# A change to a kernel

A Trainium2 kernel in raw Bass. Each change is traced through the code before it is run; then its result is given, and at the end why.

## The inputs

From the reference program:

~~~python
D_MODEL = 1024
BATCH = 1
SEQ = 256
DEPTH = 1
HEAD_DIM = 64
GRID_W = 64
NA_HEADS = 8
NA_KH_MAX = 8
NA_KW = 16
NA_QCB = NA_KW
NA_SPAN = 2 * NA_KW
SW_HEADS = 8
SW_KV_HEADS = 2
SW_WINDOW = 128
SW_BLOCK = 128
T5_BUCKETS = 32
T5_MAX_DIST = 128
FFN_HIDDEN = -(-8 * D_MODEL // (3 * 256)) * 256
A_W = NA_HEADS * HEAD_DIM
B_QW = SW_HEADS * HEAD_DIM
B_KVW = SW_KV_HEADS * HEAD_DIM
IN_WIDTHS = [A_W, A_W, A_W, B_QW, B_KVW, B_KVW, D_MODEL, D_MODEL]
IN_WIDTH = sum(IN_WIDTHS)
IN_SPLITS = list(np.cumsum(IN_WIDTHS)[:-1])
RMS_EPS = 1e-6
NEG_INF = -1e30
CHUNK = 64
MIX_WIDTH = D_MODEL
RET_WIDTH = MIX_WIDTH // 2
RWKV_WIDTH = MIX_WIDTH - RET_WIDTH
RET_HEADS = 4
RET_HEAD_DIM = RET_WIDTH // RET_HEADS
RWKV_HEAD_DIM = 64
RWKV_HEADS = RWKV_WIDTH // RWKV_HEAD_DIM
DECAY_LORA = 64
AAA_LORA = 64
GATE_LORA = 128
RWKV_COLS = 3 * RWKV_WIDTH + DECAY_LORA + AAA_LORA + GATE_LORA
IN_COLS = 4 * RET_WIDTH + RWKV_COLS
N_GROUPS = 4
EXPERTS_PER_GROUP = 8
TOP_K = 2
def setup_inputs(seed=0):
    out = dict(first_inputs(seed))
    for name, value in second_inputs(seed + 1).items():
        if name != "x":
            out[name + "_2"] = value
    return out
def setup_inputs(seed=0):
    import zlib
    import numpy as np
    out = dict(_drawn_inputs(seed))
    spreads = {}
    factors = {'q_norm_a': 3.502,
     'k_norm_a': 3.23,
     'q_norm_b': 4.144,
     'k_norm_b': 4.974,
     'sink_b': 6.514,
     't5_table': 3.097,
     'ret_gn_gain_2': 3.738,
     'rwkv_k_k_2': 3.939,
     'rwkv_gn_gain_2': 7.001,
     'norm2_gain_2': 2.877,
     'b_route_group_2': 8.0,
     'b_route_expert_2': 3.577,
     'final_norm_gain_2': 2.852}
    for name, (base, spread) in spreads.items():
        noise = np.random.default_rng([zlib.crc32(name.encode()), seed]).standard_normal(out[name].shape)
        drawn = base * np.exp(spread * noise) if base else spread * noise
        out[name] = __import__('jax').numpy.asarray(drawn.astype(out[name].dtype))
    for name, factor in factors.items():
        out[name] = (out[name] * factor).astype(out[name].dtype)
    return out
~~~

## The kernel

This version passes the check below. Parts that the changes do not touch are left out, as marked.

~~~python
from contextlib import ExitStack
import numpy as np
import concourse.bass as bass
from concourse import mybir
F32 = mybir.dt.float32
F32R = mybir.dt.float32r
I32 = mybir.dt.int32
ALU = mybir.AluOpType
ACT = mybir.ActivationFunctionType
AX = mybir.AxisListType.X
P = 128
T = 256
# ... lines 13 to 27 left out
RET_H, RET_D = 4, 128
# ... lines 29 to 33 left out
E = 32
EG = 4
CAP = 32
NG = E // EG
# ... lines 38 to 79 left out
def constants():
# ... lines 81 to 106 left out
    half = RET_D // 2
    inv = np.float32(10000.0) ** (-np.arange(half, dtype=np.float32) / np.float32(half))
# ... lines 109 to 120 left out
def t5_one_hot():
    rel = np.arange(-(T - 1), T + 1)
    half, exact = 16, 8
    n = np.abs(rel)
    large = exact + (np.log(np.maximum(n, 1) / exact) / np.log(128 / exact) * (half - exact)).astype(np.int32)
    bucket = (rel > 0) * half + np.where(n < exact, n, np.minimum(large, half - 1))
# ... lines 127 to 130 left out
def plan_fills():
# ... lines 132 to 181 left out
    for u in range(FFK // 2):
        for name in ("gate", "up"):
            if u == 0 and name == "up":
# ... lines 185 to 278 left out
def build(nc, A, out):
# ... lines 280 to 289 left out
    with ExitStack() as ctx:
        def sb(name, shape, dt=F32):
            return ctx.enter_context(nc.sbuf_tensor(name, shape, dt))
        def sem(name):
            return ctx.enter_context(nc.semaphore(name))
# ... lines 295 to 308 left out
        lora, gup, sig_g = (cst[:, slice(*HELD[n])] for n in ("lora", "gup", "gate"))
        tanh_w = cst[0:64, slice(*HELD["tanh"])]
# ... lines 311 to 319 left out
        def area(lay, name, *shape, of=None):
# ... lines 321 to 324 left out
            elif len(shape) == 3:
                v = v.rearrange("p (a b c) -> p a b c", a=shape[0], b=shape[1])
            elif len(shape) == 4:
# ... lines 328 to 391 left out
        quad = [piece(QUAD * n, EG, 4 * 512) for n in range(NQ)]
        quad = [[q[:, j] for j in range(EG)] for q in quad]
# ... lines 394 to 399 left out
        G, Gw = (area(LE, n, NT, EG, CAP, of=spent) for n in ("G", "Gw"))
# ... lines 401 to 407 left out
        GT_last = [GT_pair[j // 2].rearrange("p (j t q) -> p j t q", j=2, t=NT)[:, j % 2] for j in range(EG)]
# ... lines 409 to 418 left out
        def slot_of(place, j):
            lo = 2 * QUAD * place + SLOT * j
            return arena[:, lo:lo + SLOT]
# ... lines 422 to 439 left out
        e2, gp, w1, w2 = (rt[:, 598 + 2 * n:600 + 2 * n] for n in range(4))
# ... lines 441 to 454 left out
        gain3_in = sem("gain3_in")
        down0_filled = sem("down0_filled")
        gt_second_filled = sem("gt_second_filled")
        gt_second_ready = sem("gt_second_ready")
        quarters_ready = sem("quarters_ready")
        scatter_opened = sem("scatter_opened")
        first_in = [sem(f"first_in{n}") for n in range(2)]
        first_hi = sem("first_hi")
        first_lo = sem("first_lo")
        slot_in = [sem(f"slot_in{n}") for n in range(NSLOT)]
        down_read = sem("down_read")
        half_read = sem("half_read")
        hi_ready = sem("hi_ready")
        lo_ready = sem("lo_ready")
        feat_hi = sem("feat_hi")
        feat_lo = sem("feat_lo")
        hT_hi = sem("hT_hi")
        hT_lo = sem("hT_lo")
        filled = sem("psum_filled")
        emptied = {w: sem(f"psum_emptied_{w}") for w in ("act", "dve")}
        dve_step = sem("dve_step")
        act_step = sem("act_step")
        rms_ready = sem("rms_ready")
        var_ready = sem("var_ready")
        root_ready = sem("root_ready")
        eps_ready = sem("eps_ready")
        xn_ready = sem("xn_ready")
        diag_ready = sem("diag_ready")
        cross_copied = sem("cross_copied")
        gate_scaled = sem("gate_scaled")
        silu_done = sem("silu_done")
        h_scaled = sem("h_scaled")
        qk_ready = sem("qk_ready")
        max_ready = sem("max_ready")
        exp_ready = sem("exp_ready")
        gates_ready = sem("gates_ready")
        y_ready = sem("y_ready")
        lerp_ready = sem("lerp_ready")
        lora_act = sem("lora_act")
        keys_mixed = sem("keys_mixed")
        key_gate = sem("key_gate")
        sel_ready = sem("sel_ready")
        kk2_ready = sem("kk2_ready")
        kn_ready = sem("kn_ready")
        kn_first = sem("kn_first")
        scan_ready = sem("scan_ready")
        decay_ready = sem("decay_ready")
        rot_ready = sem("rot_ready")
        rw_ready = sem("rw_ready")
        x0_ready = sem("x0_ready")
        mixed_ready = sem("mixed_ready")
        group_ready = sem("group_ready")
        e2_ready = sem("e2_ready")
        route_ready = sem("route_ready")
        share_ready = sem("share_ready")
        share_step = sem("share_step")
        comb_ready = sem("comb_ready")
        count_ready = sem("count_ready")
        quad_in = [[sem(f"quad_in{n}_{k}") for k in range(4)] for n in range(NQ + 1)]
        quad_in.append([sem("x_place_in")])
        quad_in.append({j: sem(f"split_place_in{j}") for j in SPLIT})
        pieces_read = sem("pieces_read")
        onehot_ready = sem("onehot_ready")
        shares_ready = sem("shares_ready")
        at_copied = sem("at_copied")
        u_first = sem("u_first")
        y_first = sem("y_first")
        centre_ready = sem("centre_ready")
        merge_ready = sem("merge_ready")
        oh1_ready = sem("oh1_ready")
        gathered = sem("gathered")
        xg_ready = sem("xg_ready")
        silu_ready = sem("silu_ready")
        h_ready = sem("h_ready")
        gt_filled = sem("gt_filled")
        gt_ready = sem("gt_ready")
        last_in = [sem(f"last_in{k}") for k in range(3)]
        extra_in = sem("extra_in")
        ring_in = [[sem(f"ring_in{n}_{j}") for j in range(EG)] for n in range(2)]
        tail_square = sem("tail_square")
        tail_gained = sem("tail_gained")
        out_ready_act = sem("out_ready_act")
        hT_filled = sem("hT_filled")
        hT_ready = sem("hT_ready")
        d0_ready = sem("d0_ready")
        d1_ready = sem("d1_ready")
        scattered = sem("scattered")
        shifted = sem("shifted")
        factor_ready = sem("factor_ready")
        out_ready = sem("out_ready")
        out_done = sem("out_done")
        rpb = A["rpb"]
        RPB = rpb.shape[1]
        rpb_copies = nc.dram_tensor("rpb_copies", (8, GRID_W, RPB), F32, kind="Internal").ap()
        t5_copies = nc.dram_tensor("t5_copies", (8, P, REL), F32, kind="Internal").ap()
        def kxn(w, lo, n):
            return w[:, lo:lo + n].rearrange("(k p) n -> p k n", p=P)
        units, uname = [], {}
        def unit(name, *parts):
            uname[name] = len(units)
            units.append(parts)
        w_in, w_in2 = A["w_in"], A["w_in_2"]
        for u in range(9):
            lo = 512 * u if u < 4 else (2048 if u == 4 else NQKV + 512 * (u - 5))
            n = 256 if u == 4 else 512
            unit(("p1", u), (0, DK, n, kxn(w_in, lo, n)))
        unit(("br", 0), (0, 4, D, kxn(A["w_branch_a"], 0, D)))
        unit(("br", 1), (0, 4, D, kxn(A["w_branch_b"], 0, D)))
        for n in range(2):
            unit(("wo", n), (0, DK, 512, kxn(A["w_out"], 512 * n, 512)))
        for u in range(FFK // 2):
            unit(("ffn", u), (0, DK, 256, kxn(A["w_gate"], 256 * u, 256)),
                 (2048, DK, 256, kxn(A["w_up"], 256 * u, 256)))
        for u in range(-(-FFK // 4)):
            kn = min(4, FFK - 4 * u)
            unit(("down", u), (0, kn, D, A["w_down"][512 * u:512 * u + kn * P, :].rearrange("(k p) n -> p k n", p=P)))
        unit(("rw", 3), (0, DK, 256, kxn(w_in2, 2048 + 1536, 256)))
        for u in (1, 0, 2):
            unit(("rw", u), (0, DK, 512, kxn(w_in2, 2048 + 512 * u, 512)))
        for u in range(4):
            unit(("p2", u), (0, DK, 512, kxn(w_in2, 512 * u, 512)))
        unit(("wo2", 0), (0, DK, 512, kxn(A["w_out_2"], 0, 512)))
        unit(("wo2", 1), (0, DK, 256, kxn(A["w_out_2"], 512, 256)), (2048, DK, 256, kxn(A["w_out_2"], 768, 256)))
        loads_so_far, unit_level = [0] * NSLOT, []
        for n, parts in enumerate(units):
            loads_so_far[n % NSLOT] += 16 * len(parts)
            unit_level.append(loads_so_far[n % NSLOT])
        last_fill = {}
        for u in range(9):
            last_fill[("p1", u)] = ("p1", u, 0 if u == 4 else 1)
        for br in range(2):
            last_fill[("br", br)] = ("br", br, 1, 1)
        for n in range(2):
            last_fill[("wo", n)] = ("wo", n, 1)
            last_fill[("wo2", n)] = ("wo2", n, 1)
        for u in range(FFK // 2):
            last_fill[("ffn", u)] = ("up", u, 1)
        last_fill[("rw", 3)] = ("rw", 6)
        for u in range(3):
            last_fill[("rw", u)] = ("rw", 2 * u + 1)
        for u in range(4):
            last_fill[("p2", u)] = ("p2", u, 1)
        last_fill[("down", 5)] = ("down", 1, 1)
        names = list(uname)
        def wview(name, part=0, of=None):
            n = uname[name]
            off, k, w, _ = units[n][part]
            return piece((n % NSLOT) * SLOT + off, k, w, of=of)
        chunks, chunk_of, chunk_last = [], {}, []
        def chunk(name, c, view, hi, last):
            chunk_of[name, c] = len(chunks)
            chunks.append((name, view, hi))
            chunk_last.append(last)
        def cols256(name, c):
            return lambda of: wview(name, 0, of)[:, :, 256 * c:256 * c + 256]
        halved = []
        def halves(name, hi):
            for c in range(2):
                chunk(name, c, lambda of, c=c: wview(name, 0, of)[:, 4 * c:4 * c + 4, :], hi[c],
                      (*name, 1) if c else ("half", len(halved)))
# ... lines 615 to 631 left out
        for n in range(FFK):
            u, c = n // 2, n % 2
            chunk(("ffn", u), c, lambda of, u=u, c=c: wview(("ffn", u), c, of), ring[n % 4], (("gate", "up")[c], u, 1))
# ... lines 635 to 640 left out
            chunk(("rw", c // 2), c % 2, cols256(("rw", c // 2), c % 2), ring[n % 3], ("rw", c))
        turns = [ring[(n + len(RW_ORDER)) % 3] for n in range(8)]
        for u in range(3):
            halves(("p2", u), turns[2 * u:2 * u + 2])
        for c in range(2):
            chunk(("p2", 3), c, cols256(("p2", 3), c), turns[6 + c], ("p2", 3, c))
        for c in range(2):
            chunk(("wo2", 0), c, cols256(("wo2", 0), c), W_RING[c], ("wo2", 0, c))
        for c in range(2):
            chunk(("wo2", 1), c, lambda of, c=c: wview(("wo2", 1), c, of), W_RING[(2 + c) % 3], ("wo2", 1, c))
        before, taken = [], {}
        for g, (_, _, hi) in enumerate(chunks):
            before.append(taken.get(hi))
            taken[hi] = g
        def hi_view(g):
            _, view, hi = chunks[g]
            view, rounded, high = view(arena), view(ring_r), hi_r[hi]
            k, n = view.shape[1], view.shape[2]
            step = hi[1] - hi[0]
            if step == CHUNK // 2:
                return high[:].rearrange("p (k n) -> p k n", k=k), view, rounded
            high = high[:].rearrange("p (a r) -> p a r", a=2)[:, :, 0:CHUNK // 2].rearrange("p a (k n) -> p a k n", n=n)
            return [high] + [w.rearrange("p (a k) n -> p a k n", a=2) for w in (view, rounded)]
        def hi_cols(g, k, lo, n):
            _, view, hi = chunks[g]
            at_ = k * view(arena).shape[2] + lo
            at_ = hi[at_ // (CHUNK // 2)] - hi[0] + at_ % (CHUNK // 2)
            return hi_r[hi][:, at_:at_ + n]
        def lo_cols(g, k, lo, n):
            return chunks[g][1](ring_r)[:, k, lo:lo + n]
        def wait_chunk_read(eng, g):
            if chunk_last[g] and chunk_last[g][0] == "half":
                eng.wait_ge(half_read, chunk_last[g][1] + 1)
            elif chunk_last[g]:
                wait_filled(eng, *chunk_last[g])
            else:
                name, c = next(key for key, n in chunk_of.items() if n == g)
                eng.wait_ge(down_read, 2 * name[1] + c + 1)
        def wait_split(eng, g):
            eng.wait_ge(lo_ready, g + 1)
        def wait_filled(eng, *key):
            eng.wait_ge(filled, index[key] + 1)
        def wait_emptied(eng, *key):
            eng.wait_ge(emptied[who_of[key]], turn[key] + 1)
        def bank(*key):
            return psum[:, index[key] % 8, :]
        def bank_pair(*key):
            n = index[(*key, 0)] % 8
            assert index[(*key, 1)] % 8 == n + 1
            return psum[:, n:n + 2, :].rearrange("p f (s t) -> p f s t", s=2)
        class Steps:
            def __init__(self, eng, s):
                self.eng, self.sem, self.n, self.drains = eng, s, 0, 0
            def link(self, ins):
                ins.then_inc(self.sem, 1)
                self.n += 1
                self.eng.wait_ge(self.sem, self.n)
            def empty_pair(self, who, ins, *key):
                for n in range(2):
                    assert who_of[(*key, n)] == who and turn[(*key, n)] == self.drains
                    self.drains += 1
                ins.then_inc(emptied[who], 2)
                self.eng.wait_ge(emptied[who], self.drains)
            def empty(self, who, ins, *key):
                assert who_of[key] == who and turn[key] == self.drains, (key, turn[key], self.drains)
                self.drains += 1
                ins.then_inc(emptied[who], 1)
                self.eng.wait_ge(emptied[who], self.drains)
        PARAMS_IN = 16
        ROWS_IN = 16 * 2
        LATER_IN = 16 * 5
        block = ctx.enter_context(nc.Block())
        moe_w = {"gate": A["w_gate_2"], "up": A["w_up_2"], "down": A["w_down_2"]}
        QUADS_PER_GROUP = 6
        ALLQ = NG * QUADS_PER_GROUP
        SPACED = ((2, 0), (2, 1), (2, 2), (NQ, 0), (NQ, 1), (3, 3), (3, 2))
# ... lines 717 to 723 stand in the diff
            return [quad[at][i][:, 512 * n:512 * n + 512] for n in range(4)] if (at, i) in SPACED else [quad[at][i]]
        def ring_level(r, pair, s, j):
            place = s % 2
            in_pair = pair * (16 * SETS // 2)
            if isinstance(r, int):
                return in_pair + 16 * ((s - 1) // 2 if place else (s - 2) // 2)
            return r * ROUND_IN + in_pair + (RING_END[place][j] - ROUND_IN + 16 * (s // 2 + 1))
        GATHERS = ((6, (0, 1)), (5, (2, 3)), (7, (4, 5, 6, 7)))
        GATHERED_AT = ((0, 0), (0, 2), (1, 0))
        def bc(ap, n):
            return ap.unsqueeze(len(ap.shape)).to_broadcast([*ap.shape, n])
        @block.sync
        def _(sp):
            for t in range(NT):
                nc.sync.dma_start(x[:, t, :], A["x"][t * P:(t + 1) * P, :]).then_inc(x_in[t], 16)
            for n, parts in enumerate(units):
                if n >= NSLOT:
                    old = names[n - NSLOT]
                    if old in last_fill:
                        wait_filled(sp, *last_fill[old])
                    else:
                        sp.wait_ge(down_read, 2 * old[1] + 2)
                if n == 0:
                    off, k, w, src = parts[0]
                    for ks, landed in ((slice(0, 2), first_in[0]), (slice(2, 4), first_in[1]), (slice(4, 8), slot_in[0])):
                        nc.sync.dma_start(piece(off, k, w)[:, ks, :], src[:, ks, :]).then_inc(landed, 16)
                    continue
                for off, k, w, src in parts:
                    nc.sync.dma_start(piece((n % NSLOT) * SLOT + off, k, w), src).then_inc(slot_in[n % NSLOT], 16)
            def load_set(r, pair, s, read, js=range(EG)):
                gp, kind = s // 3, ("gate", "up", "down")[s % 3]
                e0 = pair * (2 * EG) + gp * EG
                w = moe_w[kind][e0:e0 + EG] if isinstance(e0, int) else moe_w[kind][bass.ds(e0, EG)]
                w = w.rearrange("j (p k) n -> p j (k n)", p=P)
                for j in js:
                    if read is not None:
                        sp.wait_ge(pieces_read, read[j] if isinstance(read, dict) else read + (j + 1))
                    nc.sync.dma_start(slot_of(s % 2, j), w[:, j, :]).then_inc(ring_in[s % 2][j], 16)
            def half_of(q, e):
                w = moe_w[("gate", "up", "down")[q // 2]][e].rearrange("(p k) n -> p (k n)", p=P)
                return w[:, 2048 * (q % 2):2048 * (q % 2) + 2048]
            def first_load(at, j, *steps, lo=0, hi=4):
                w, col = half_of(*held_in[at, j]), 0
                for n, part in enumerate(first_parts(at, j)):
                    if lo <= n < hi:
                        if steps:
                            wait_filled(sp, *steps[n])
                        nc.sync.dma_start(part, w[:, col:col + part.shape[1]]).then_inc(quad_in[at][j], 16)
                    col += part.shape[1]
            def moe_stream(r, first):
                if first:
                    inv = lambda *names: [("inv", *name) for name in names]
                    wait_filled(sp, "ro", NT - 1)
                    first_load(2, 0, ("natl", "K", 1), ("natl", "V", 1), ("vraw", 1), *inv(("P2", 1)))
                    first_load(2, 1, *inv(("P2T", 1), ("X1", 1), ("P4", 1), ("P4T", 1)))
                    wait_emptied(sp, "mat", "Aak", 1)
                    first_load(NQ, 0, *inv(("T16T", 0), ("Z1", 0), ("Z1", 1), ("X4", 1)))
                    first_load(3, 3, ("mat", "Arb", 1), *inv(("Z2", 0), ("Z2", 1)), ("mT", 0, 0))
                    sp.wait_ge(mixed_ready, 1)
                    first_load(2, 2, ("Q", 0), ("Q", 1), ("gn", 0), ("gn", 1))
                    first_load(NQ, 1, *inv(("TT", 0), ("TT", 1)), ("WT", 0), ("WT", 1))
                    first_load(3, 2, ("mat", "Ark", 1), ("St", 1), ("U", 2, 1), ("mT", 1, 0))
                    sp.wait_ge(mixed_ready, NT)
                    wait_filled(sp, "U", NCH - 1, 1)
                    first_load(2, 3)
                    wait_filled(sp, "Y", 1, 1)
                    first_load(3, 0)
                    first_load(3, 1)
                    sp.wait_ge(mixed_ready, 2 * NT)
                    first_load(NQ, 2)
                    first_load(1, 2)
                    first_load(NQ + 2, 3, hi=2)
                    wait_filled(sp, "wo2", 0, 1)
                    first_load(1, 0)
                    first_load(1, 1)
                    first_load(0, 3)
                    wait_filled(sp, "wo2", 1, 0)
                    first_load(1, 3)
                    first_load(0, 0)
                    wait_filled(sp, "wo2", 1, 1)
                    first_load(NQ + 2, 2)
                    first_load(NQ + 2, 3, lo=2)
                    first_load(0, 1)
                    first_load(0, 2)
                    wait_filled(sp, "logit", NT - 1)
                    first_load(NQ, 3)
                    sp.wait_ge(xn_ready, 2 * NT)
                    sp.wait_ge(scattered, 2 * NT)
                    first_load(NQ + 1, 0)
                    load_set(0, 0, 3, {2: 4}, (2,))
                    load_set(0, 0, 3, {0: 5}, (0,))
                    sp.wait_ge(pieces_read, 8 + 3)
                    nc.sync.dma_start(quad[EXTRA_AT[0]][EXTRA_AT[1]], half_of(*EXTRA)).then_inc(extra_in, 16)
                    load_set(0, 0, 3, {1: 6}, (1,))
                    load_set(0, 0, 4, {0: 13, 2: 16}, (0, 2))
                    load_set(0, 0, 3, {3: 22}, (3,))
                    load_set(0, 0, 4, {3: 14, 1: 20}, (3, 1))
                    load_set(0, 0, 5, 8 * 3 + 4)
# ... lines 822 to 829 stand in the diff
                    sp.wait_ge(pieces_read, LAST * 48 + 8 * (s - 2) + 4 + EG)
                    for n, (lo, hi) in enumerate(((0, 2048), (2048, 3072), (3072, 4096))):
                        nc.sync.dma_start(slot_of(s % 2, EG - 1)[:, lo:hi], w[:, lo:hi]).then_inc(last_in[n], 16)
                else:
                    sp.wait_ge(pieces_read, r * (4 * ALLQ))
                    for s in range(SETS):
                        load_set(r, 0, s, r * (4 * ALLQ) + 8 * (s - 2) + 4 if s > 1 else None)
                    with sp.Fori(1, NG // 2) as pair:
                        for s in range(SETS):
                            load_set(r, pair, s, r * (4 * ALLQ) + pair * 48 + 8 * (s - 2) + 4)
            moe_stream(0, True)
            sp.wait_ge(count_ready, 1)
            most = sp.value_load(cnt[0:1, 0:1], min_val=0, max_val=T)
            with sp.If(most > CAP):
                with sp.Fori(1, ROUNDS) as r:
                    with sp.If(most > r * CAP):
                        moe_stream(r, False)
            for part, (t, n) in enumerate(((0, 1), (0, 0), (1, 0))):
                sp.wait_ge(out_ready, part + 1)
                cols_ = slice(512 * n, 512 * n + 512)
                nc.sync.dma_start(out[t * P:(t + 1) * P, cols_], xn[:, t, cols_]).then_inc(out_done, 16)
            sp.wait_ge(out_done, 16 * 2 * NT)
        @block.gpsimd
        def _(pool):
            pool.wait_ge(rpb_copied, 16)
            for h in range(8):
                for half in range(2):
                    src = bass.AP(tensor=rpb_copies.tensor, offset=h * GRID_W * RPB + (5 - half) * 31 + 15,
                                  ap=[[RPB - 1, GRID_W], [31, 6], [1, GRID_W]])
                    nc.gpsimd.dma_start(biasA[64 * half:64 * half + 64, h], src).then_inc(biasA_in, 16)
            pool.wait_ge(t5_stored, 16)
            src = bass.AP(tensor=t5_copies.tensor, offset=P - 1, ap=[[REL - 1, P], [P * REL, 8], [1, EXT]])
            nc.gpsimd.dma_start(biasB, src).then_inc(biasB_in, 16)
            lo = COLS["norm3"][0]
            for a in range(8):
                nc.gpsimd.dma_start(gain3[16 * a:16 * a + 16, :],
                                    A["cols"][:, lo + a:lo + a + 1].rearrange("(b k) a -> b (k a)", k=DK),
                                    allow_slow_non_contiguous=True).then_inc(gain3_in, 16)
            steps = [0]
            def link(ins):
                ins.then_inc(share_step, 1)
                steps[0] += 1
                pool.wait_ge(share_step, steps[0])
            ptt = nc.gpsimd.tensor_tensor
            pool.wait_ge(share_ready, 1)
            link(ptt(w2, w1, e2, ALU.mult))
            pool.wait_ge(route_ready, 1)
            link(ptt(oh1, oh1, bc(w1, E), ALU.mult))
            link(ptt(oh2, oh2, bc(w2, E), ALU.mult))
            ptt(comb, oh1, oh2, ALU.add).then_inc(comb_ready, 1)
            pool.wait_ge(pieces_read, 8)
            nc.gpsimd.dma_start(final_gain, A["final_gain"].to_broadcast([P, D])).then_inc(gain_in, 16)
        @block.tensor
        def _(pe):
            begun = set()
            def begin(*key):
                n = index[key]
                assert n not in begun and (n < 8 or n - 8 in begun), key
                begun.add(n)
                if n >= 8:
                    wait_emptied(pe, *fills[n - 8][0])
                return psum[:, n % 8, :]
            def end(ins):
                ins.then_inc(filled, 1)
            mm, tr = nc.tensor.matmul, nc.tensor.transpose
            def mm_halves(o, lhs, rhs, start, stop):
                for r in (slice(0, 64), slice(64, 128)):
                    ins = mm(o[r], lhs[:, r], rhs, start=start, stop=stop, skip_group_check=True)
                return ins
            def transposes(key, sources, ready):
                b = begin(*key).rearrange("p (k q) -> p k q", q=P)
                ready()
                for k, s in enumerate(sources):
                    ins = tr(b[:, k, :], s, ident)
                end(ins)
# ... lines 905 to 1113 left out
            for u in range(5):
# ... lines 1115 to 1118 left out
                elif u:
# ... lines 1120 to 1130 left out
            def scores(i):
# ... lines 1132 to 1135 left out
                for pair in range(2):
                    for par in range(2):
                        rows_ = slice(64 * par, 64 * par + 64)
# ... lines 1139 to 1216 left out
            for u in range(FFK // 2):
                for c, name in enumerate(("gate", "up")):
# ... lines 1219 to 1246 left out
            for c in RW_ORDER:
# ... lines 1248 to 1261 left out
                if c == 4:
                    banks = [begin("kn", h).rearrange("p (f t) -> p f t", f=2) for h in range(2)]
                    pe.wait_ge(kn_ready, 1)
                    for f in range(2):
                        if f:
                            pe.wait_ge(kn_first, 2)
                        for h in range(2):
                            r = slice(32 * (2 * h + f), 32 * (2 * h + f) + 32)
# ... lines 1270 to 1315 left out
            def head_rows(par):
                return slice(64 * par, 64 * par + 64)
            def tokens(t, c):
                return slice(P * t + CH * c, P * t + CH * c + CH)
# ... lines 1320 to 1353 left out
            for name, _ in INVERSE:
                lhs, rhs, needs = steps[name]
                for t in range(NT):
                    b = begin("inv", name, t).rearrange("p (i q) -> p i q", i=8)
                    for need in needs:
                        if need == "mat A":
                            wait_emptied(pe, "mat", "A", 1)
                        elif need == "merge16":
                            pe.wait_ge(merge_ready, 1)
                        elif need == "merge32":
                            pe.wait_ge(merge_ready, 2)
                        elif need == "X0":
# ... lines 1366 to 1392 left out
            def state_add(b, c, side, right):
                t, r = c // 2, slice(64 * (c % 2), 64 * (c % 2) + 64)
# ... lines 1395 to 1545 left out
                for n in range(2):
                    ins = mm(ybank[t, n], ident, x[:, t, 512 * n:512 * n + 512], start=True, stop=False, skip_group_check=True)
                    ins.then_inc(scattered, 1)
            b = begin("rank")
            pe.wait_ge(route_ready, 1)
            mm_halves(b[:, 0:E], con("before"), selr[:, 0, :], True, True)
            mm_halves(b[:, E:2 * E], con("ones"), selr[:, 0, :], True, False)
            end(mm_halves(b[:, E:2 * E], con("before"), selr[:, 1, :], False, True))
            b = begin("count")
            for t in range(NT):
                ins = mm_halves(b[:, 0:E], con("ones"), selr[:, t, :], t == 0, t == NT - 1)
            end(ins)
            busy(3)
            wait_emptied(pe, "rank")
            def turn_shares(bank_, first):
                b = psum[:, bank_, :].rearrange("p (j t q) -> p j t q", j=2, t=NT)
                for j in range(2):
                    for t in range(NT):
                        for c in range(4):
                            ins = mm(b[32 * c:32 * c + 32, j, t, :], Gw[:, t, first + j, :], ident, start=True, stop=True)
                return ins
            def last_downs(s, set_ready):
                banks = [MB[4], MB[7], MB[6], MB[5]]
                def scatter(j, c, t):
                    r = slice(32 * c, 32 * c + 32)
                    return mm(ybank[t, c // 2][:, 256 * (c % 2):256 * (c % 2) + 256], GT_last[j][r, t, :], d_last[j][r],
                              start=False, stop=False, skip_group_check=True)
                for j in range(EG):
                    if j == 2:
                        pe.wait_ge(gt_ready, NG)
                    elif j == 3:
                        pe.wait_ge(gt_second_ready, 1)
                    for k in range(4):
                        if j == EG - 1:
                            pe.wait_ge(last_in[(0, 0, 1, 2)[k]], 16)
                        elif k == 0:
                            set_ready(s, j)
                        w = slot_of(s % 2, j)
                        for c in range(4):
                            at_ = 1024 * k + 256 * c
                            ins = mm(psum[32 * c:32 * c + 32, banks[j], 0:256], hhT[:, k, 32 * j:32 * j + 32], w[:, at_:at_ + 256],
                                     start=k == 0, stop=k == 3, skip_group_check=True)
                        if k == 1:
                            ins.then_inc(pieces_read, 1)
                    if j == 0:
                        ins.then_inc(down0_filled, 1)
                        pe.wait_ge(gt_ready, NG)
                        pe.wait_ge(d0_ready, NG)
                    else:
                        ins.then_inc(pieces_read, 1)
                        if j == 1:
                            pe.wait_ge(d1_ready, NG)
                        else:
                            pe.wait_ge(quarters_ready, j - 1)
                    for c, t in ((0, 0), (2, 0), (1, 1), (3, 1)):
                        ins = scatter(j, c, t)
                        if (j, c) == (0, 0):
                            ins.then_inc(pieces_read, 1)
                    ins.then_inc(scatter_opened, 1)
                    pe.wait_ge(scatter_opened, j + 1)
                    for c, t in ((1, 0), (3, 0), (0, 1), (2, 1)):
                        ins = scatter(j, c, t)
                        if j == EG - 1:
                            ins.then_inc(scattered, 1)
            def moe_group(r, pair, gp, final=False):
                n = r * NG + pair * 2 + gp
                base = r * (4 * ALLQ) + pair * 48 + gp * 24
                first = isinstance(n, int) and n == 0
                def set_ready(s, j):
                    pe.wait_ge(ring_in[s % 2][j], ring_level(r, pair, s, j))
                def half_ready(m, half, j):
                    if first and (2 * m + half, j) == EXTRA:
                        pe.wait_ge(extra_in, 16)
                    elif first:
                        at, i = CELL[2 * m + half, j]
# ... lines 1621 to 1626 stand in the diff
                    return slot_of((3 * gp + m) % 2, j)[:, 2048 * half + lo:2048 * half + lo + 512]
                def gather(step):
                    bank_, ks = GATHERS[step]
                    b = psum[:, MB[bank_], :].rearrange("p (k s) -> p k s", k=4)
                    for k in ks:
                        for t in range(NT):
                            ins = mm(b[:, k - ks[0], :], xn[:, t, k * P:(k + 1) * P],
                                     G[:, t].rearrange("p e s -> p (e s)"), start=t == 0, stop=t == NT - 1)
                    ins.then_inc(gathered, 1)
                pe.wait_ge(onehot_ready, n + 1)
                gather(0)
                gather(1)
                for m in range(2):
                    for half in range(2):
                        if m == 0 and half == 1:
                            if isinstance(n, int) and n == 0:
                                wait_emptied(pe, "count")
                            gather(2)
                        for k in range(4):
                            if m == 0 and (half, k) in GATHERED_AT:
                                pe.wait_ge(xg_ready, 3 * n + GATHERED_AT.index((half, k)) + 1)
                            for j in range(EG):
                                if k == 0:
                                    half_ready(m, half, j)
                                ins = mm(psum[32 * j:32 * j + 32, MB[4 + m], :], xg[:, 4 * half + k, 32 * j:32 * j + 32],
                                         weights(m, half, j, 512 * k), start=half == 0 and k == 0,
                                         stop=half == 1 and k == 3, skip_group_check=True)
                                if k == 3:
                                    ins.then_inc(pieces_read, 1)
                pe.wait_ge(shares_ready, n + 1)
                if final:
                    turn_shares(MB[6], 0).then_inc(gt_filled, 1)
                else:
                    b = psum[:, MB[6], 0:2 * P].rearrange("p (t q) -> p t q", t=NT)
                    for t in range(NT):
                        ins = tr(b[:, t, :], Gw[:, t].rearrange("p e s -> p (e s)"), ident)
                    ins.then_inc(gt_filled, 1)
                pe.wait_ge(h_ready, n + 1)
                b = psum[:, MB[7], :].rearrange("p (k s) -> p k s", k=4)
                for k in range(4):
                    ins = tr(b[:, k, :], hh[:, k * P:(k + 1) * P], ident)
                ins.then_inc(hT_filled, 1)
                if final:
                    turn_shares(MB[5], 2).then_inc(gt_second_filled, 1)
                pe.wait_ge(hT_ready, n + 1)
                if final:
                    last_downs(3 * gp + 2, set_ready)
                    return
                def down(j, k, half):
                    at_ = 1024 * (k % 2) + 512 * half
                    return mm(psum[32 * j:32 * j + 32, MB[4 + half], :], hhT[:, k, 32 * j:32 * j + 32],
                              weights(2, k // 2, j, at_), start=k == 0, stop=k == 3, skip_group_check=True)
                for k in range(2):
                    for half in range(2):
                        for j in range(EG):
                            if k == 0 and half == 0:
                                half_ready(2, 0, j)
                            ins = down(j, k, half)
                            if k == 1 and half == 1:
                                ins.then_inc(pieces_read, 1)
                for half in range(2):
                    for k in range(2, 4):
                        for j in range(EG):
                            if k == 2 and half == 0:
                                half_ready(2, 1, j)
                            ins = down(j, k, half)
                            if k == 3 and half == 1:
                                ins.then_inc(pieces_read, 1)
                    if half == 0:
                        ins.then_inc(down0_filled, 1)
                pe.wait_ge(gt_ready, n + 1)
                for half in range(2):
                    pe.wait_ge((d0_ready, d1_ready)[half], n + 1)
                    for t in range(NT):
                        ins = mm(ybank[t, half], GT[:, t, :], dd[:, half, :], start=False, stop=False, skip_group_check=True)
                        ins.then_inc(scattered, 1)
            def moe_round(r):
                if isinstance(r, int):
# ... lines 1705 to 1707 left out
                    with pe.Fori(0, NG // 2 - 1) as pair:
                        moe_group(r, pair, 1)
                        moe_group(r, pair + 1, 0)
                else:
                    with pe.Fori(0, NG // 2) as pair:
                        for gp in range(2):
                            moe_group(r, pair, gp)
            def last_group():
                moe_group(0, NG // 2 - 1, 1, final=True)
# ... lines 1717 to 1728 left out
        def _(act):
# ... lines 1730 to 1755 left out
            def first_high(n, made):
                high, view, _ = hi_view(0)
                ks = slice(2 * n, 2 * n + 2)
# ... lines 1759 to 1897 left out
            for u in range(FFK // 2):
# ... lines 1899 to 1906 left out
                wait_filled(act, "up", u, 1)
                fn(hTl[:, 2 * u:2 * u + 2, :], bank_pair("up", u)[:, :, 1], ACT.Copy).then_inc(cross_copied, 1)
# ... lines 1909 to 2022 left out
            for c in range(NCH):
# ... lines 2024 to 2026 left out
                r = slice(64 * (c % 2), 64 * (c % 2) + 64)
# ... lines 2028 to 2052 left out
            for t in range(NT):
                fn(e4[:, t, :], e4[:, t, :], ACT.Exp, accum_out=gp[:, t:t + 1]).then_inc(exp_ready, 1)
            act.wait_ge(e2_ready, 1)
            fn(e2, e2, ACT.Exp).then_inc(exp_ready, 1)
            def moe_group(r, pair, gp):
                n = r * NG + pair * 2 + gp
                base = r * (4 * ALLQ) + pair * 48 + gp * 24
                act.wait_ge(pieces_read, base + 8)
# ... lines 2061 to 2065 left out
            def moe_round(r):
                with act.Fori(0, NG // 2) as pair:
                    for gp in range(2):
                        moe_group(r, pair, gp)
# ... lines 2070 to 2072 left out
            with act.If(most > CAP):
                with act.Fori(1, ROUNDS) as r:
                    with act.If(most > r * CAP):
                        moe_round(r)
                        act.wait_ge(scattered, r * (4 * NG) + (4 + 4 * NG))
                        fn(st[:, 12:13], eps_col[:, 0:1], ACT.Copy)
            fn(warm[:], eps_col[:, 0:1], ACT.Sqrt)
            for t in range(NT):
                act.wait_ge(scattered, 4 * NG + 2 * (t + 1))
# ... lines 2082 to 2094 left out
        def _(dve):
# ... lines 2096 to 2127 left out
            def resid_low(n, j):
# ... lines 2129 to 2131 left out
                cols_ = slice(2 * j, 2 * j + 2)
                tt(low[:, cols_, :], v_[:, cols_, :], high[:, cols_, :].bitcast(F32), ALU.subtract).then_inc(feat_lo, 1)
# ... lines 2134 to 2138 left out
            def norm_T():
# ... lines 2140 to 2149 left out
                def first_low(n, before, made):
                    high, view_, part = hi_view(0)
                    ks = slice(2 * n, 2 * n + 2)
# ... lines 2153 to 2265 left out
            for br in range(2):
# ... lines 2267 to 2269 left out
                for n in range(2):
# ... lines 2271 to 2282 left out
                    elif br:
# ... lines 2284 to 2286 left out
                    elif n == 0:
# ... lines 2288 to 2310 left out
            for u in range(FFK // 2):
# ... lines 2312 to 2317 left out
                wait_filled(dve, "up", u, 1)
                dve.wait_ge(cross_copied, 2 * u + 2)
                h = hTl[:, 2 * u:2 * u + 2, :]
                v.empty_pair("dve", tt(h, h, bank_pair("up", u)[:, :, 0], ALU.add), "up", u)
# ... lines 2322 to 2518 left out
            for c in range(NCH):
                r = slice(64 * (c % 2), 64 * (c % 2) + 64)
# ... lines 2521 to 2589 left out
            empty(stt(rank, bank("rank")[:, 0:NT * E].rearrange("p (t e) -> p t e", t=NT), CHOSEN, selr, ALU.add, ALU.mult), "rank")
            def one_hot(es):
                slots = con("slot").unsqueeze(1).unsqueeze(1).to_broadcast([P, NT, EG, CAP])
                tt(G, slots, rank[:, :, es].unsqueeze(3).to_broadcast([P, NT, EG, CAP]), ALU.is_equal).then_inc(onehot_ready, 1)
            one_hot(slice(0, EG))
            wait_filled(dve, "count")
            empty(red(rt[:, 606:607], bank("count")[:, 0:E], AX, ALU.max), "count")
            nc.vector.tensor_copy(cnt[:, 0:1], rt[:, 606:607]).then_inc(count_ready, 1)
            dve.wait_ge(exp_ready, 16 + NT + 1)
            link(stt(w1, e2, 1.0, gp, ALU.add, ALU.mult))
            nc.vector.reciprocal(w1, w1).then_inc(share_ready, 1)
            def moe_group(r, pair, gp_, final=False):
                n = r * NG + pair * 2 + gp_
                base = r * (4 * ALLQ) + pair * 48 + gp_ * 24
                e0 = pair * (2 * EG) + gp_ * EG
                es = slice(e0, e0 + EG) if isinstance(e0, int) else bass.ds(e0, EG)
# ... lines 2606 to 2617 left out
                tt(Gw, G, comb[:, :, es].unsqueeze(3).to_broadcast([P, NT, EG, CAP]), ALU.mult).then_inc(shares_ready, 1)
                gathered_part(2)
                dve.wait_ge(pieces_read, base + 16)
# ... lines 2621 to 2625 left out
                if final:
# ... lines 2627 to 2629 left out
                    for j, bank_, ready in ((1, MB[7], d1_ready), (2, MB[6], quarters_ready), (3, MB[5], quarters_ready)):
                        dve.wait_ge(pieces_read, base + 16 + 2 * (j + 1))
# ... lines 2632 to 2634 left out
                dve.wait_ge(pieces_read, base + 24)
                nc.vector.tensor_copy(dd[:, 1, :], psum[:, MB[5], :]).then_inc(d1_ready, 1)
            def moe_round(r):
                if isinstance(r, int):
                    moe_group(r, 0, 0)
                    held_count.append(dve.value_load(cnt[0:1, 0:1], min_val=0, max_val=T))
                    with dve.Fori(0, NG // 2 - 1) as pair:
                        moe_group(r, pair, 1)
                        moe_group(r, pair + 1, 0)
                    moe_group(r, NG // 2 - 1, 1, final=True)
                else:
                    with dve.Fori(0, NG // 2) as pair:
# ... lines 2647 to 2653 left out
            with dve.If(most > CAP):
                with dve.Fori(1, ROUNDS) as r:
                    with dve.If(most > r * CAP):
# ... lines 2657 to 2660 left out
                        dve.wait_ge(scattered, r * (4 * NG) + (4 + 4 * NG))
                        nc.vector.memset(rt[:, 608:609], 0.0)
            dve.wait_ge(gain_in, 16)
            def gained(t, n):
                cols_ = slice(512 * n, 512 * n + 512)
                tt(xn[:, t, cols_], psum[:, MB[2 * t + n], :], final_gain[:, cols_], ALU.mult).then_inc(tail_gained, 1)
# ... lines 2667 to 2673 left out
            dve.wait_ge(scattered, 4 * NG + 4)
# ... lines 2675 to 2685 left out
def kernel(**inputs):
# ... lines 2687 to 2714 left out
    A = {k: nc.dram_tensor(f"in_{k}", a.shape, F32, kind="ExternalInput").ap() for k, a in arrays.items()}
# ... lines 2716 to 2719 left out
~~~

## The check

Each version is built for the chip and then run in the instruction-level simulator with its race detector on. The run must end, and the outputs must be finite and agree with the reference within bounds. A version can fail by a data race, a semaphore race, a deadlock, NaN or inf, wrong values, a read of memory that it has not written, or a refusal by the build. The simulator fills memory that was never written with NaN and refuses most reads of bytes that still belong to an earlier tile.

## Change 1, to the kernel above

~~~diff
--- before.py
+++ after.py
@@ -717,7 +717,7 @@
         SETS = 2 * 3
         LAST = NG // 2 - 1
         ROUND_IN = 16 * (NG // 2) * SETS // 2
-        RING_END = [[16 * (NG * 3 // 2 - 2)] * EG, [16 * (NG * 3 // 2 - 1)] * (EG - 1) + [16 * (NG * 3 // 2 - 2)]]
+        RING_END = [[16 * (NG * 3 // 2 - 1)] * EG, [16 * (NG * 3 // 2 - 1)] * (EG - 1) + [16 * (NG * 3 // 2 - 2)]]
         def first_parts(at, i):
             if at == NQ + 2:
                 return SPLIT[i]
@@ -822,8 +822,16 @@
                     with sp.Fori(1, LAST) as pair:
                         for s in range(SETS):
                             load_set(0, pair, s, pair * 48 + 8 * (s - 2) + 4)
-                    for s in range(SETS - 1):
+                    for s in range(SETS - 2):
                         load_set(0, LAST, s, LAST * 48 + 8 * (s - 2) + 4)
+                    s = SETS - 2
+                    w = moe_w["up"][E - EG:E].rearrange("j (p k) n -> p j (k n)", p=P)
+                    for half in range(2):
+                        cols_ = slice(2048 * half, 2048 * half + 2048)
+                        for j in range(EG):
+                            if half == 0:
+                                sp.wait_ge(pieces_read, LAST * 48 + 8 * (s - 2) + 4 + j + 1)
+                            nc.sync.dma_start(slot_of(s % 2, j)[:, cols_], w[:, j, cols_]).then_inc(ring_in[s % 2][j], 16)
                     s = SETS - 1
                     load_set(0, LAST, s, LAST * 48 + 8 * (s - 2) + 4, range(EG - 1))
                     w = moe_w["down"][E - 1].rearrange("(p k) n -> p (k n)", p=P)
@@ -1621,6 +1629,8 @@
                         pe.wait_ge(quad_in[at][i], 16 * len(first_parts(at, i)))
                     elif half == 0:
                         set_ready(3 * gp + m, j)
+                    elif final and m == 1:
+                        pe.wait_ge(ring_in[(3 * gp + m) % 2][j], RING_END[(3 * gp + m) % 2][j])
                 def weights(m, half, j, lo):
                     if first:
                         return first_held(2 * m + half, j, lo)
~~~

### Trace

1. The hunks, in order.
 - Hunk 1: `RING_END[0]` goes from `16 * (NG * 3 // 2 - 2)` to `16 * (NG * 3 // 2 - 1)` for all four `j`. `RING_END[1]` stays.
 - Hunk 2: in `moe_stream`, the LAST pair's `load_set` loop stops one set earlier. Set `s = SETS - 2` is loaded by hand, as two column halves per slot on the sync queue. Both halves increment `ring_in[s % 2][j]`.
 - Hunk 3: in the tensor block's `half_ready`, a branch `elif final and m == 1` waits `ring_in[...][j]` up to `RING_END`.

2. Constants. E=32 and EG=4 give NG=8, SETS=6, LAST=3, ROUND_IN=16*4*6//2=192. `RING_END[0]` was 160 and becomes 176. `RING_END[1]` is [176, 176, 176, 160].

3. Does 176 equal the increments that `ring_in[0][j]` receives in round 0?
 - Pair 0 loads sets 3, 4 and 5 through `load_set`. Only set 4 has place 0, so the level is 16.
 - Pair 1 loads sets 0, 2 and 4 into place 0, giving 64. Pair 2 gives 112.
 - Pair 3 now loads set 0 (128) and set 2 (144) through `load_set`. The hand-written set 4 adds 16 for half 0 (160) and 16 for half 1 (176).

 The total agrees with the new constant. In later rounds `ring_level` gives r*192 + in_pair + (176 - 192 + 16*(s//2+1)). For r=1, pair 0, s=0 that is 192 = 176 + 16, so later rounds stay consistent.

4. Are source and destination right for set 4? In `load_set`, s=4 means gp=1, kind "up", e0=3*8+4=28. The new text uses `moe_w["up"][E - EG:E]`, experts 28 to 31, with the same rearrange string. `cols_` is 0:2048 and then 2048:4096, on both `slot_of(s % 2, j)` and `w[:, j, cols_]`. The reader takes `slot_of((3 * gp + m) % 2, j)[:, 2048 * half + lo:2048 * half + lo + 512]` with lo = 512*k, k = 0..3. Half 0 therefore reads columns 0 to 2047 and half 1 columns 2048 to 4095. Shapes, bytes and halves agree.

5. Can the new loads overwrite data still being read? The previous tenant of place 0 is set 2 of pair 3, the down weights of gp=0. The wait is `LAST * 48 + 8 * (s - 2) + 4 + j + 1` = 144+16+4+j+1 = 165+j. For gp=0 the base is 144. Gate raises `pieces_read` to 152, up to 160, the down weights' first halves to 164, and their second halves to 165 through 168 in order of j. So 165+j follows the last read of slot j. Half 1 carries no wait of its own, but it is issued after half 0's waits on the same sequencer, and each covers the whole slot. No overwrite hazard is found.

6. Can sync and PE block each other? The loads of set 4 wait for at most 168, which PE reaches at the end of gp=0 without needing set 4. Set 5 waits for 144+24+4+j+1 = 173+j, the gate second halves of the final group (base 168, gate 169 to 176). Those need set 3 only. Set 4 is issued completely before that wait. The final group's up needs set 4, and nothing in that load depends on it. No cycle appears.

7. Which waits does PE make for set 4? The final call is `moe_group(0, NG // 2 - 1, 1, final=True)`, so n=7, gp=1, pair=3, and `first` is False. At m=1:
 - half 0, k=0, each j: `set_ready(4, j)` waits `ring_in[0][j]` >= `ring_level(0, 3, 4, j)`. `r` is an int, so the value is 3*48 + 16*((4-2)//2) = 144 + 16 = 160.
 - half 1, k=0, each j: the new branch waits for `RING_END[0][j]` = 176.

 At m=0 the branch is not taken. Down in the final group goes through `last_downs`, which calls `set_ready(5, j)` on place 1 at unchanged levels.

8. Is 160 on `ring_in[0][j]` reached only by the first half's DMA? The issue sequence on sync is half 0 for j=0,1,2,3, then half 1 for j=0,1,2,3:

 `nc.sync.dma_start(slot_of(s % 2, j)[:, cols_], w[:, j, cols_]).then_inc(ring_in[s % 2][j], 16)`

 Between the half 0 DMA of slot j and its half 1 DMA there is no wait for the first to land. There is no `sp.wait_ge` on `ring_in` at all, and `if half == 0` removes even the `pieces_read` wait from the second pass. From level 144, two DMAs of 16 each are in flight on one semaphore.

9. Does queue order rescue it? Both are HWDGE transfers from SP over the same row of rings. The Trainium skill's page on DMA says that each participating engine posts its own +1, that the engines finish independently, and that completion is not FIFO per issuing engine. It names this case: with two DMAs in flight sharing one semaphore, a wait for the first's full count can be met early because the second's engine completions fill it. Here 144 + 8 increments of half 0 + 8 of half 1 also makes 160. Some SDMA engines can run ahead into half 1 while others still write half 0. The wait at 160 can thus be met by different increments, and it does not prove that columns 0 to 2047 of slot j have landed. The matmul of the up weights at half 0 then reads unordered bytes. The suspicion holds.

10. Do the other shared DMA semaphores already contain such a partial wait? `quad_in[at][i]` receives four DMAs for SPACED places, but PE waits for `16 * len(first_parts(at, i))`, the full total. The ordinary `ring_in` loads follow one another only after `pieces_read` shows that PE has consumed the earlier set, which PE read after waiting for its level, so only one load per semaphore is in flight. Where a part is awaited early, separate semaphores are used: `first_in[0]`, `first_in[1]` and `slot_in[0]` for unit 0, and `last_in[0..2]` for the last down expert. The new 160 wait is a partial-total wait on a semaphore with two DMAs in flight.

11. Is the second wait sound? 176 needs all 32 increments of both halves, so half 1 is proven landed there. That is after half 0's matmuls were issued, so it cannot order the earlier reads.

12. Weighing. Counts, shapes, sources, slot reuse and later rounds all close, and no deadlock is visible. The one fault is the wait for 160 on `ring_in[0][j]` in the final group's up, half 0. It rests on how the two DMAs are issued rather than on their timing, so a detector of ambiguous waits should meet it in any run. The same gap also leaves the weight read unordered, but the semaphore wait comes before that read. The forecast is a semaphore race at that wait.

Verdict before the run: it fails with a semaphore race (chance of passing: 7 in 100).

### Result

The version failed with a semaphore race.

~~~text
SemaphoreRace: PE (I-6580) waits for semaphore $219 ring_in0_0 >= 160, which can be met by SP (I-448) (incremented it to 160) and also by SP (I-455) (incremented it to 176): on hardware the wait may pass after either.
~~~

## Trying a fix

Steps 8 and 9 found it: I-6580 is PE's `set_ready` wait for 160 on `ring_in0_0`; SP's I-448 and I-455 are slot 0's two halves. All four slots share the slip. The second halves need their own semaphores, and `RING_END[0]` its old total.

~~~diff
--- before.py
+++ after.py
@@ -532,4 +532,5 @@
         extra_in = sem("extra_in")
         ring_in = [[sem(f"ring_in{n}_{j}") for j in range(EG)] for n in range(2)]
+        up_second_in = [sem(f"up_second_in{j}") for j in range(EG)]
         tail_square = sem("tail_square")
         tail_gained = sem("tail_gained")
@@ -718,5 +719,5 @@
         LAST = NG // 2 - 1
         ROUND_IN = 16 * (NG // 2) * SETS // 2
-        RING_END = [[16 * (NG * 3 // 2 - 1)] * EG, [16 * (NG * 3 // 2 - 1)] * (EG - 1) + [16 * (NG * 3 // 2 - 2)]]
+        RING_END = [[16 * (NG * 3 // 2 - 2)] * EG, [16 * (NG * 3 // 2 - 1)] * (EG - 1) + [16 * (NG * 3 // 2 - 2)]]
         def first_parts(at, i):
             if at == NQ + 2:
@@ -832,5 +833,6 @@
                             if half == 0:
                                 sp.wait_ge(pieces_read, LAST * 48 + 8 * (s - 2) + 4 + j + 1)
-                            nc.sync.dma_start(slot_of(s % 2, j)[:, cols_], w[:, j, cols_]).then_inc(ring_in[s % 2][j], 16)
+                            landed = up_second_in[j] if half else ring_in[s % 2][j]
+                            nc.sync.dma_start(slot_of(s % 2, j)[:, cols_], w[:, j, cols_]).then_inc(landed, 16)
                     s = SETS - 1
                     load_set(0, LAST, s, LAST * 48 + 8 * (s - 2) + 4, range(EG - 1))
@@ -1631,5 +1633,5 @@
                         set_ready(3 * gp + m, j)
                     elif final and m == 1:
-                        pe.wait_ge(ring_in[(3 * gp + m) % 2][j], RING_END[(3 * gp + m) % 2][j])
+                        pe.wait_ge(up_second_in[j], 16)
                 def weights(m, half, j, lo):
                     if first:
~~~

Level 160 on each `ring_in[0][j]` now counts only the first half, and 16 on `up_second_in[j]` only the second. With `RING_END[0]` at 160, round 1 starts at 176, one load later, so later rounds agree. The new risk is four more semaphores: from $219 the printed order ends near $242, under 256, though the block may take some as well. Slot reuse is unchanged, so a pass is likely. Chance of passing: 91 in 100.

The patched version passed the check.

The run confirms that giving the second halves their own semaphores, with their wait, clears the reported race and that the four added semaphores build; the patched version was not run on a chip. The patch cures the fault: each partial wait can now be met only by its own half, and the two-halves loading survives. It adds no wait and takes four semaphores. The restored total was not tested alone. The printed lines show no other place to mend.

## Why change 1 failed

Among DMA loads on one semaphore, an increment that a wait does not count is safe only when ordered after that wait or after the increments it counts; the second half's was neither. The Trainium skill's DMA page supplies the reason: SDMA engines finish independently. Before the change each increment of 16 on `ring_in[n][j]` came from one load of a whole slot, fenced by `pieces_read` from the next. A chip would be exposed too: the page reports stale reads on trn2 from such sharing. Not run on a chip.

The trace in hindsight. Steps 7 to 9 decided it: the partial wait, two unfenced DMAs on one semaphore, and engines that finish independently.

Recounted and holding for the failing version: the levels in steps 3 and 7, the slot reuse thresholds 165 to 168, the set 5 waits from 173, and 192 for the first load of round 1. In the patched version that last level is 176, because `ring_in[0][j]` ends round 0 at 160.

The result settles the doubt in step 8. The patched version keeps the column split and the load order and passes, which is consistent with steps 4 to 6. The unordered weight read in step 12 comes from the same fault, and the patched version lacks it.

To carry over. When a wait counts only some of the increments on a semaphore, as when a DMA load is split and an early part is awaited, check that every other increment is ordered after the wait or after the increments it counts. Among DMA loads, one that is ordered after neither races with the wait; such an order, or a separate semaphore, removes the race.
